# A change to a kernel

A Trainium2 kernel in raw Bass. Each change is traced through the code before it is run; then its result is given, and at the end why.

## The inputs

From the reference program:

~~~python
D_MODEL = 1024
BATCH = 1
SEQ = 256
DEPTH = 2
CHUNK = 64
N_MIXERS = 2
ROPE_THETA = 500000.0
EPS = 1e-6
A_HEADS = 16
A_KV_HEADS = 4
A_HEAD_DIM = 64
A_ROT = A_HEAD_DIM // 4
IDX_HEADS = 8
IDX_DIM = 64
IDX_ROT = IDX_DIM // 4
IDX_TOPK_MAX = 256
IDX_WEIGHT_SCALE = (IDX_HEADS ** -0.5) * (IDX_DIM ** -0.5)
A_QBLK = CHUNK
A_IN = A_HEADS * A_HEAD_DIM + 2 * A_KV_HEADS * A_HEAD_DIM + IDX_HEADS * IDX_DIM + IDX_DIM + IDX_HEADS
B_HEADS = 16
B_NOPE = 64
B_ROPE = 32
B_V = 64
B_Q_LORA = 384
B_KV_LORA = 256
B_QBLK = 128
B_IN = B_Q_LORA + B_KV_LORA + B_ROPE
D_FF = 4 * D_MODEL
N_A = (DEPTH + 1) // 2
N_B = DEPTH // 2
N_META = 16
POOL_WINDOWS = (2, 4, 8, 16)
N_POOL_GROUPS = len(POOL_WINDOWS)
POOL_GROUP = D_MODEL // N_POOL_GROUPS
DIFF_HEAD_DIM = 64
DIFF_HEADS = D_MODEL // (2 * DIFF_HEAD_DIM)
D_FF_2 = 256 * ((8 * D_MODEL // 3 + 255) // 256)
Q_BLOCK = 128
N_POOL_LAYERS = (DEPTH + 1) // 2
N_ATTN_LAYERS = DEPTH // 2
_drawn_inputs = setup_inputs
def setup_inputs(seed=0):
    out = dict(first_inputs(seed))
    for name, value in second_inputs(seed + 1).items():
        if name != "x":
            out[name + "_2"] = value
    return out
def setup_inputs(seed=0):
    import zlib
    import numpy as np
    out = dict(_drawn_inputs(seed))
    spreads = {}
    factors = {'b_q_norm': 8.0,
     'b_kv_norm': 8.0,
     'ffn_norm_post_2': 3.556,
     'mix_norm_post_2': 2.851,
     'attn_lambda_q1_2': 5.519,
     'attn_lambda_k1_2': 5.336,
     'attn_lambda_q2_2': 7.352,
     'attn_subln_2': 5.179}
    for name, (base, spread) in spreads.items():
        noise = np.random.default_rng([zlib.crc32(name.encode()), seed]).standard_normal(out[name].shape)
        drawn = base * np.exp(spread * noise) if base else spread * noise
        out[name] = __import__('jax').numpy.asarray(drawn.astype(out[name].dtype))
    for name, factor in factors.items():
        out[name] = (out[name] * factor).astype(out[name].dtype)
    return out
~~~

## The kernel

This version passes the check below. Parts that the changes do not touch are left out, as marked.

~~~python
from contextlib import ExitStack
import math
import numpy as np
import concourse.bass as bass
from concourse import mybir
F32 = mybir.dt.float32
F32R = mybir.dt.float32r
I32 = mybir.dt.int32
ACT = mybir.ActivationFunctionType
ALU = mybir.AluOpType
AX = mybir.AxisListType
ds = bass.ds
P = 128
D = 1024
KD = D // P
SEQ = 256
META = 16
T2 = SEQ + META
CHUNK = 64
TOPK = 64
EPS = 1e-6
THETA = 500000.0
A_HEADS, A_KV, HD = 16, 4, 64
A_ROT = HD // 4
IDX_HEADS = 8
IDX_SCALE = (IDX_HEADS ** -0.5) * (HD ** -0.5)
A_SCALE = HD ** -0.5
Q_COLS, KV_COLS, QI_COLS = A_HEADS * HD, A_KV * HD, IDX_HEADS * HD
B_HEADS, B_NOPE, B_ROPE, B_V = 16, 64, 32, 64
B_QK = B_NOPE + B_ROPE
# ... lines 31 to 38 left out
DIFF_HEADS = 8
# ... lines 40 to 42 left out
NEG = -1e30
TAKEN = -3e38
SINGLES = [(k, k + 1) for k in range(KD)]
PAIRS = [(k, k + 2) for k in range(0, KD, 2)]
C_ID = 0
C_INVA = C_ID + P
C_INVB = C_INVA + 1
C_RA = C_INVB + 1
C_RB = C_RA + P
C_CHUNK = C_RB + B_QK
C_CAUSAL = C_CHUNK + 2 * SEQ
C_ALL = C_CAUSAL + 2 * T2
# ... lines 55 to 58 left out
GAIN = {}
# ... lines 60 to 107 left out
    def add(self, name, k=1):
        self.n[name] = self.n.get(name, 0) + k
        return self.n[name]
    def get(self, name):
        return self.n.get(name, 0)
class Gemm:
    def __init__(self, name, sizes, units, reader="dve_evac", dmas=None):
        self.name, self.sizes, self.units, self.reader = name, sizes, units, reader
        self.dmas = dmas or [1] * len(sizes)
def plan():
    def mlp(i):
        return [Gemm(f"mlp_up{i}", [KD * 256] * (KF // 2), KF // 2), Gemm(f"mlp_down{i}", [16 * P] * (KD * 2), KD)]
# ... lines 120 to 126 stand in the diff
        Gemm("b_out", [KD * 256] * 4, 4), *mlp(1),
        *ffn(0), Gemm("pool", [8 * 256], 4, "act_evac"), *ffn(1),
        *ffn(2), Gemm("qkv", [KD * 256] * 12, 12), Gemm("w_o", [KD * 256] * 4, 4, "act_evac"), *ffn(3),
    ]
# ... lines 131 to 134 left out
        g.c0, g.u0, g.r0 = chunk, unit, read[g.reader]
        g.before = dict(read)
# ... lines 137 to 143 left out
def two_blocks_kernel(nc, A, consts, window, out):
# ... lines 145 to 147 left out
    with ctx:
        def sb(name, shape, dt=F32):
            return ctx.enter_context(nc.sbuf_tensor(name, shape, dt))
        def sem(name):
            return ctx.enter_context(nc.semaphore(name))
        cursor = [(nc.sbuf_base + 63) // 64 * 64]
        def place(name, shape, dt=F32, offset=None):
            size = 4 * int(np.prod(shape[1:]))
            if offset is None:
                offset = cursor[0]
                cursor[0] += (size + 31) // 32 * 32
                assert cursor[0] <= nc.sbuf_usable_end, name
            return nc.alloc_sbuf_tensor_at(name, shape, dt, offset=offset)
# ... lines 161 to 164 left out
        XH = place("xg_high", [P, KD, T2], F32R)
        XL = place("xg_low", [P, KD, T2], F32R)
        F = place("mixer_out", [P, KD, T2])
        cst = place("constants", [P, C_ALL])
        winv = place("window_inverse", [P, len(WINDOWS), T2])
        ones = place("ones", [P, P])
        eps = place("epsilon", [P, 1])
        gain = place("gains", [P, N_VEC_A + N_VEC_B])
        squares = place("squares", [P, KD, T2])
        sq = [squares[:, 2 * i:2 * i + 2] for i in range(2)]
        sqsum = place("square_sum", [P, T2])
# ... lines 176 to 178 left out
        rstd = place("rstd", [P, T2])
        ta = [place(f"evac_a{i}", [P, 2, T2]) for i in range(2)]
        tb = [place(f"evac_b{i}", [P, 2, T2]) for i in range(2)]
        cosA, sinA, cosB, sinB = (place(n, [P, SEQ]) for n in ("cos_a", "sin_a", "cos_b", "sin_b"))
        lam = place("lambda_cols", [P, 8])
# ... lines 184 to 189 stand in the diff
        region_end = cursor[0]
        sub = [region]
        def alias(name, shape, dt=F32):
            t = place(name, shape, dt, offset=sub[0])
            sub[0] += 4 * int(np.prod(shape[1:]))
            assert sub[0] <= region_end, name
            return t
        Sm = [alias(f"scores{i}", [P, 2, T2]) for i in range(2)]
        Pr = [alias(f"probs{i}", [P, 2, T2]) for i in range(2)]
        PT = [alias(f"probs_T{i}", [P, 4, P]) for i in range(2)]
        O = alias("attn_out", [P, 2, D])
        per_layer = sub[0]
        qA = alias("a_q", [P, 8, SEQ])
        kA = alias("a_k", [P, 2, SEQ])
# ... lines 204 to 210 stand in the diff
        top8 = alias("a_top8", [P, 8])
        sub[0] = per_layer
        qB = alias("b_q", [P, B_HEADS, SEQ])
        kB = alias("b_k", [P, B_HEADS, SEQ])
# ... lines 215 to 240 left out
        vF = F
        ident = cst[:, C_ID:C_ID + P]
        rotA, rotB = cst[:, C_RA:C_RA + P], cst[0:B_QK, C_RB:C_RB + B_QK]
        acc = [ctx.enter_context(nc.psum_tensor(f"acc{i}", [P, 2, 512], F32)) for i in range(2)]
        sp = [ctx.enter_context(nc.psum_tensor(f"spare{i}", [P, 2, 512], F32)) for i in range(2)]
        normps = sp[1][:, 1]
        rstd2 = place("rstd_second", [P, T2])
        names = """x_in meta_in vec_in const_in window_in pos_in lambda_in w_landed0 w_landed1 w_high w_low w_used
# ... lines 249 to 255 stand in the diff
        block = ctx.enter_context(nc.Block())
        @block.sync
        def _(sp_):
            def load_chunk(c, src, it=None, per=0, parts=None):
                if c >= 2 or it is not None:
                    sp_.wait_ge(S["w_low"], at(c - 1, it, per))
                dst = raw[c % 2]
                if parts is None:
                    k, n = src.shape[1], src.shape[2]
                    sp_.dma_start(dst[:, 0:k * n].rearrange("p (k n) -> p k n", k=k), src)\
                        .then_inc(S[f"w_landed{c % 2}"], 16)
                else:
                    k = src.shape[1]
                    wide = sum(n for _, n in parts)
                    v = dst[:, 0:k * wide].rearrange("p (k n) -> p k n", k=k)
                    o = 0
                    for j, (col, n) in enumerate(parts):
                        sp_.dma_start(v[:, :, o:o + n], src[:, :, col:col + n])\
                            .then_inc(S[f"w_landed{c % 2}"], 16)
                        o += n
# ... lines 276 to 301 left out
            for i in range(2):
                sp_.dma_start(xrows[:, i], A["x"][0, i * P:(i + 1) * P, :]).then_inc(S["x_in"], 16)
            w = rows(A["a_w_in"][0])
            c, qi0 = G["a_in"].c0, Q_COLS + 2 * KV_COLS
# ... lines 306 to 317 stand in the diff
            for j, (a, b) in enumerate(((0, 256), (256, 512), (512, 672))):
                load_chunk(G["b_in"].c0 + j, w[:, :, a:b])
            straight("q_up", A["b_w_q_up"][0], 4 * B_QK)
            for j in range(4):
                c = G["kv_up"].c0 + j
                sp_.wait_ge(S["w_low"], c - 1)
# ... lines 324 to 344 left out
        def _(pool):
            pool.memset(ones[:], 1.0)
            pool.memset(eps[:], EPS).then_inc(S["ones_set"], 1)
# ... lines 348 to 352 left out
        def _(pe):
            n = Counts()
            def begin(g, but=0):
                for name, value in g.before.items():
                    if value:
                        pe.wait_ge(S[name], value - (but if name == "dve_evac" else 0))
            def wait_unit(g, j, it=None, per=0):
                if j >= 2:
                    pe.wait_ge(S[g.reader], at(g.r0 + j - 1, it, per))
            def three(dst, high_w, low_w, high, low, first, last):
                pe.matmul(dst, high_w, high, start=first, stop=False)
                pe.matmul(dst, high_w, low, start=False, stop=False)
# ... lines 365 to 382 stand in the diff
                            w, rows_ = tiles(c, k, m)
                        ins = three(acc[u % 2][0:rows_, m, 0:T], *w, XH[:, k, T0:T0 + T], XL[:, k, T0:T0 + T],
                                    k == 0, k == KD - 1)
                ins.then_inc(S["w_used"], 1)
            def xg_waits(groups):
                waits = [None] * KD
                for a, b in groups:
                    waits[a] = (S["xg_ready"], n.add("xg_ready"))
                return waits
# ... lines 392 to 395 left out
            def turn_rope(g, j, rows_, tiles, rot):
                u = g.u0 + j
                pe.wait_ge(S["dve_evac"], g.r0 + j + 1)
                pe.matmul(sp[0][0:rows_, u % 2, 0:tiles * SEQ], rot, ta[u % 2][0:rows_, 0:tiles, 0:SEQ],
                          start=True, stop=True).then_inc(S["rope_turned"], 1)
            def down(g, T, K, chunks):
                kc = K // chunks
                def unit(j, it=None):
# ... lines 404 to 406 left out
                    for q in range(chunks):
                        c = g.c0 + j * chunks + q
                        pe.wait_ge(S["w_low"], at(c + 1, it, 2 * chunks))
# ... lines 410 to 415 left out
                        ins.then_inc(S["w_used"], 1)
# ... lines 417 to 440 left out
            def turn_v(g, tiles, token_tiles, src=vF):
                pe.wait_ge(S["dve_evac"], g.r0 + g.units)
                done = n.get("v_ready")
                q = 0
                for t0, nt in token_tiles:
                    for first in range(0, tiles, 4):
                        if q >= 4:
                            pe.wait_ge(S["v_ready"], done + q - 3)
                        for m in range(first, min(first + 4, tiles)):
                            ins = pe.transpose(sp[(q // 2) % 2][0:nt, q % 2, (m - first) * P:(m - first + 1) * P],
                                               src[:, m, t0:t0 + nt], ident)
                        ins.then_inc(S["v_turned"], 1)
                        q += 1
                pe.wait_ge(S["v_ready"], n.add("v_ready", q))
            def attention(pieces, scores, prob_tiles, values, probs_by):
# ... lines 456 to 470 left out
                def make_out(p):
# ... lines 472 to 474 left out
                    tiles = prob_tiles(pieces[p][0])
# ... lines 476 to 495 left out
            def turn_out(signal, value):
                pe.wait_ge(S[signal], value)
# ... lines 498 to 514 left out
                pe.transpose(sp[1][:, j, 0:rows_], vec_rows[j][:, :], ident[0:rows_, 0:rows_])
            for k in range(KD):
                ins = pe.transpose(sp[0][:, 0, k * META:(k + 1) * META], meta_rows[:, k * P:(k + 1) * P],
                                   ident[0:META, 0:META])
            ins.then_inc(S["vec_turned"], 1)
# ... lines 520 to 564 stand in the diff
                      lambda i, m, c, kt, nk: vA[:, kt, (2 * (m // 4) + c) * HD:(2 * (m // 4) + c + 1) * HD],
                      "exp_done")
            turn_out("o_read", n.get("o_read"))
            g = G["a_out"]
            for j in range(4):
                wide(g, j, META, SEQ, oT_waits() if j == 0 else None)
# ... lines 571 to 573 left out
            wide(g, 0, META, SEQ, xg_waits(SINGLES))
# ... lines 575 to 581 left out
            def latent_unit(g, j, last, tiles, k0, KK, rows_, it=None):
# ... lines 583 to 588 left out
                ins.then_inc(S["w_used" if last else "part_full"], 1)
# ... lines 590 to 593 left out
            for j in range(8):
                c = g.c0 + j // 2
                if j % 2 == 0:
                    pe.wait_ge(S["w_low"], c + 1)
# ... lines 598 to 612 left out
            for j in range(8):
# ... lines 614 to 616 left out
                def keys(u, c=c):
# ... lines 618 to 686 left out
        def unit_full(g, j):
            if g.name in ("q_up", "kv_up", "pool"):
                per_chunk = g.units // len(g.sizes)
                if j % per_chunk < per_chunk - 1:
                    done = {"q_up": 0, "kv_up": 4, "pool": 8}[g.name]
                    return S["part_full"], done + j // per_chunk * (per_chunk - 1) + j % per_chunk + 1
                return S["w_used"], g.c0 + j // per_chunk + 1
            chunks = len(g.sizes) // g.units
            return S["w_used"], g.c0 + (j + 1) * chunks
        @block.scalar
        def _(act):
            n = Counts()
            def link(ins):
                ins.then_inc(S["act_step"], 1)
                act.wait_ge(S["act_step"], n.add("act_step"))
            def split(c, it=None, per=0):
                if c >= N_CHUNKS:
                    return
                act.wait_ge(S[f"w_landed{c % 2}"], at(LANDED[c], it, 8 * per))
                if c >= 2:
                    act.wait_ge(S["w_used"], at(c - 1, it, per))
                act.activation(whi[c % 2][:, 0:SIZES[c]], raw[c % 2][:, 0:SIZES[c]], ACT.Copy).then_inc(S["w_high"], 1)
            def high_parts(a, b, gcol, T0, T, src):
                for k in range(a, b):
                    ins = act.activation(XH[:, k, T0:T0 + T], src[:, k, T0:T0 + T], ACT.Identity,
                                         scale=gain[:, gcol + k:gcol + k + 1])
                ins.then_inc(S["xg_high"], 1)
            def make_squares(a, b, T0, T, width, src):
                act.activation(squares[:, a:b, 0:T], src[:, a:b, T0:T0 + T], ACT.Square,
                               scale=width ** -0.5).then_inc(S["sq_made"], 1)
            def xg(gcol, T0, T, waits=(1, 1, 1, 1), high=True):
                for (a, b), k in zip(PAIRS, waits):
# ... lines 719 to 729 left out
            def residual(g, gcol, then):
                for j in range(4):
                    if j < 3:
                        split(g.c0 + j + 2)
                    act.wait_ge(S["dve_evac"], g.r0 + j + 1)
                    make_squares(2 * j, 2 * j + 2, META, SEQ, D, X)
                n.add("squares")
                act.wait_ge(S["w_used"], g.c0 + 4)
# ... lines 738 to 747 stand in the diff
                def unit(j, it=None):
                    last = j == g.units - 1
                    if not last:
                        split(g.c0 + j + 2, it, 2)
                    par = j % 2
                    act.wait_ge(S["dve_evac"], at(g.r0 + j + 1, it, 2))
                    act.activation(tb[par][:, :, 0:SEQ], ta[par][:, :, 0:SEQ], ACT.Square).then_inc(S["act_step"], 1)
# ... lines 755 to 773 left out
                def unit(j, it=None):
# ... lines 775 to 778 left out
                    act.wait_ge(S["dve_evac"], at(g.r0 + j + 1, it, 2))
                    if gcol is not None:
# ... lines 781 to 783 left out
                        act.activation(dst, src, ACT.Identity, scale=sc).then_inc(S["xg_high"], 1)
# ... lines 785 to 795 left out
            def post_unit(g, j, dst, bank, gcols, T, sq0, it=None, per=0):
                sem_, value = unit_full(g, j)
# ... lines 798 to 803 left out
                act.activation(sq[par][:, 0:len(dst), 0:T], bank[:, 0:len(dst), 0:T], ACT.Square,
                               scale=D ** -0.5).then_inc(S["act_evac"], 1)
# ... lines 806 to 844 left out
            def copy_v(dst):
                for q, (pieces, d) in enumerate(dst):
                    act.wait_ge(S["v_turned"], n.add("v_turned"))
                    act.activation(d, pieces, ACT.Copy).then_inc(S["v_ready"], 1)
            def attention(pieces, keys, slots, outs):
                s0, t0, o0 = n.get("s_read"), n.get("pt_full"), n.get("o_full")
                def exps(p):
# ... lines 852 to 854 left out
                    nk = keys(pieces[p][0])
                    for c in range(2):
                        ins = act.activation(Pr[p % 2][:, c, 0:nk], Sm[p % 2][:, c, 0:nk], ACT.Exp,
                                             bias=rowneg[:, p % 4, c:c + 1], accum_out=rowsum[:, p % 4, c:c + 1])
# ... lines 859 to 891 left out
            act.dma_start(cst[:, 0:C_RA], consts[:, 0:C_RA]).then_inc(S["ident_in"], 16)
# ... lines 893 to 902 left out
            act.dma_start(cst[:, C_RA:], consts[:, C_RA:]).then_inc(S["const_in"], 16)
# ... lines 904 to 908 left out
            for r, (sn, hf) in enumerate(((sinA, half[0]), (sinB, half[1]))):
                act.wait_ge(S["angle_ready"], r + 1)
                act.activation(sn[:], ang[r][:], ACT.Sin)
                act.activation(hf[:], ang[r][:], ACT.Sin, scale=0.5).then_inc(S["half_ready"], 1)
            act.preload_act_table_set("natural_log_exp_and_others")
            split(0)
            act.wait_ge(S["gain_ready"], 2)
            xg(GAIN["attn_norm"], META, SEQ, (4, 0, 0, 0))
            split(1)
# ... lines 918 to 934 stand in the diff
            mlp(0, GAIN["attn_norm"] + KD)
            g = G["b_in"]
            root(SEQ)
            split(g.c0 + 2)
# ... lines 939 to 943 left out
            root(SEQ)
            for j in range(4):
                split(G["q_up"].c0 + j + 2)
                if j == 0:
# ... lines 948 to 953 stand in the diff
            residual(G["b_out"], GAIN["mlp_norm"] + KD, G["mlp_up1"].c0 + 1)
            mlp(1, None)
            root(SEQ)
            PRE = GAIN["ffn_norm_pre_2"]
# ... lines 958 to 969 left out
            for j in range(4):
                sem_, value = unit_full(g, j)
                act.wait_ge(sem_, value)
                bank = acc[(g.u0 + j) % 2]
                for m in range(2):
                    k = 2 * j + m
                    ins = act.activation(ta[j % 2][:, m, :], bank[:, m, 0:T2], ACT.Identity,
                                         scale=gain[:, GAIN["pool_scale_2"] + k:GAIN["pool_scale_2"] + k + 1],
                                         bias=gain[:, GAIN["pool_b_2"] + k:GAIN["pool_b_2"] + k + 1])
                ins.then_inc(S["act_evac"], 1)
                act.wait_ge(S["act_evac"], g.r0 + j + 1)
# ... lines 981 to 985 left out
                act.wait_ge(S["sq_read"], n.get("squares") - 2)
                act.activation(sq[par][:], ta[j % 2][:], ACT.Square, scale=D ** -0.5).then_inc(S["sq_made"], 1)
# ... lines 988 to 1002 left out
            pieces = [(i, h) for h in range(DIFF_HEADS) for i in range(2)]
# ... lines 1004 to 1034 left out
        def _(dve):
# ... lines 1036 to 1038 left out
            def link(ins):
                ins.then_inc(S["dve_step"], 1)
                dve.wait_ge(S["dve_step"], n.add("dve_step"))
            def split(c, it=None, per=0):
                if c >= N_CHUNKS:
                    return
                dve.wait_ge(S["w_high"], at(c + 1, it, per))
                s = slice(0, SIZES[c])
                dve.tensor_tensor(wlo[c % 2][:, s], raw[c % 2][:, s], whi[c % 2][:, s].bitcast(F32), ALU.subtract)\
                    .then_inc(S["w_low"], 1)
            def unit_wait(g, j, it=None, per=0):
                sem_, value = unit_full(g, j)
                dve.wait_ge(sem_, at(value, it, per))
            def across(v, tiles):
                return v.unsqueeze(1).to_broadcast([v.shape[0], tiles, v.shape[1]])
# ... lines 1054 to 1096 left out
            def newton(dst, g_, v, s):
                link(dve.scalar_tensor_tensor(s, g_, -0.5, v, ALU.mult, ALU.mult))
                link(dve.tensor_tensor(s, s, g_, ALU.mult))
                link(dve.scalar_tensor_tensor(dst, s, 1.5, g_, ALU.add, ALU.mult))
            def scaled(g, j, dst, rows_, tiles, r, T, it=None, per=0):
                unit_wait(g, j, it, per)
                return dve.tensor_tensor(dst, acc[(g.u0 + j) % 2][0:rows_, 0:tiles, 0:T],
                                         across(r[0:rows_, 0:T], tiles), ALU.mult)
            def rope(u, rows_, tiles, cos, sin, dst, last=None):
                dve.wait_ge(S["rope_turned"], n.add("rope_turned"))
                x = ta[u % 2][0:rows_, 0:tiles, 0:SEQ]
                turned = sp[0][0:rows_, u % 2, 0:tiles * SEQ].rearrange("p (k t) -> p k t", k=tiles)
                dve.tensor_tensor(tb[0][0:rows_, 0:tiles, 0:SEQ], x, across(cos[0:rows_], tiles), ALU.mult)
                link(dve.tensor_tensor(tb[1][0:rows_, 0:tiles, 0:SEQ], turned, across(sin[0:rows_], tiles), ALU.mult))
                ins = dve.tensor_tensor(dst, tb[0][0:rows_, 0:tiles, 0:SEQ], tb[1][0:rows_, 0:tiles, 0:SEQ], ALU.add)
                if last:
                    ins.then_inc(S[last], 1)
                    dve.wait_ge(S[last], n.add(last))
                else:
                    link(ins)
            def rope_unit(g, j, rows_, tiles, r):
                scaled(g, j, ta[(g.u0 + j) % 2][0:rows_, 0:tiles, 0:SEQ], rows_, tiles, r, SEQ)\
                    .then_inc(S["dve_evac"], 1)
                dve.wait_ge(S["dve_evac"], g.r0 + j + 1)
# ... lines 1121 to 1126 left out
                    dve.tensor_tensor(x, x, acc[(g.u0 + j) % 2][:, :, 0:SEQ], ALU.add).then_inc(S["dve_evac"], 1)
# ... lines 1128 to 1131 left out
            def mlp(layer, gcol):
# ... lines 1133 to 1162 left out
                def down_unit(j, it=None):
# ... lines 1164 to 1166 left out
                    sem_, value = unit_full(g, j)
# ... lines 1168 to 1205 left out
            def ffn(i, T0, T, signal="x_ready", gcol=None):
                g = G[f"ffn_up{i}"]
                def pair(j, it=None, first=False, last=False):
# ... lines 1209 to 1220 left out
                    dve.tensor_tensor(a, acc[(g.u0 + j + 1) % 2][:, :, 0:T], q, ALU.mult).then_inc(S["dve_evac"], 1)
# ... lines 1222 to 1243 left out
                def unit(j, it=None):
                    if j < KD - 1:
                        split(g.c0 + j + 2, it, 2)
                    dve.wait_ge(S["act_evac"], at(g.r0 + j + 1, it, 2))
# ... lines 1248 to 1253 left out
                        unit(j, it)
                for j in range(KD - 2, KD):
                    unit(j)
                n.add("squares", KD)
# ... lines 1258 to 1264 stand in the diff
                    nk = keys(i)
                    s = Sm[p % 2][:, :, 0:nk]
                    dve.wait_ge(S["s_full"], s0 + p + 1)
                    if p >= 2:
                        dve.wait_ge(S["exp_done"], e0 + p - 1)
                    link(dve.scalar_tensor_tensor(s, sp[p % 2][:, :, 0:nk], scale, across(mask(i), 2), ALU.mult,
                                                  ALU.add))
                    dve.tensor_reduce(rowneg[:, p % 4], s, AX.X, ALU.max, negate=True).then_inc(S["s_read"], 1)
                N = len(pieces)
# ... lines 1274 to 1279 stand in the diff
                        outs(p - 3, *pieces[p - 3], o0)
                n.add("s_full", N)
                n.add("exp_done", N)
                n.add("o_full", N)
            def outs_of(heads):
                def outs(p, i, m, o0):
                    link(dve.reciprocal(rowinv[:, p % 4], rowsum[:, p % 4]))
                    dve.wait_ge(S["o_full"], o0 + p + 1)
                    dst = heads(O[:, i, :], m)
                    src = acc[1][:, p % 2, 0:2 * HD].rearrange("p (c d) -> p c d", c=2)
                    dve.tensor_tensor(dst, src, rowinv[:, p % 4].unsqueeze(2).to_broadcast([P, 2, HD]), ALU.mult)\
                        .then_inc(S["o_read"], 1)
                return outs
# ... lines 1293 to 1316 left out
            for i in range(2):
                for h in range(2):
                    dve.wait_ge(S["xrow_turned"], 2 * i + h + 1)
                    dve.tensor_copy(X[:, 4 * h:4 * h + 4, META + i * P:META + (i + 1) * P],
                                    acc[i][:, h, :].rearrange("p (k t) -> p k t", k=4)).then_inc(S["x_ready"], 1)
                    n.add("x_ready")
            dve.wait_ge(S["vec_turned"], 1)
            for j, (a, k) in enumerate(((0, N_VEC_A), (N_VEC_A, N_VEC_B))):
                dve.tensor_copy(gain[:, a:a + k], sp[1][:, j, 0:k]).then_inc(S["gain_ready"], 1)
# ... lines 1326 to 1342 left out
            link(dve.tensor_scalar(gain[:, sub_:sub_ + 1], gain[:, sub_:sub_ + 1], 1.0 - LAMBDA_INIT, None, ALU.mult))
            g = G["a_in"]
            variance(SEQ)
            dve.wait_ge(S["lam_exp"], 1)
# ... lines 1347 to 1377 stand in the diff
                        score[:, i, 0:nk]
                    ins = dve.scalar_tensor_tensor(score[:, i, 0:nk], Sm[q % 2][:, c, 0:nk],
                                                   wiA[:, i, 2 * m + c:2 * m + c + 1], add_to, ALU.mult, ALU.add)
                    if c == 0:
# ... lines 1382 to 1400 stand in the diff
            g = G["b_in"]
            variance(SEQ)
            refine(rstd, SEQ)
            for j in range(2):
                scaled(g, j, F[:, 2 * j:2 * j + 2, 0:SEQ], P, 2, rstd, SEQ).then_inc(S["dve_evac"], 1)
                split(g.c0 + j + 2)
            split(g.c0 + 4)
            unit_wait(g, 2)
# ... lines 1409 to 1412 left out
            dve.tensor_tensor(ta[u % 2][0:B_QK, 0, 0:SEQ], acc[u % 2][0:B_QK, 1, 0:SEQ], rstd[0:B_QK, 0:SEQ],
                              ALU.mult).then_inc(S["dve_evac"], 1)
# ... lines 1415 to 1436 left out
            for j in range(8):
                if j % 2 == 0:
                    h = 2 * j
                    unit_wait(g, j)
                    bank = acc[(g.u0 + j) % 2][0:B_NOPE].rearrange("p m (h t) -> p (m h) t", h=2)
                    dve.tensor_tensor(kB[0:B_NOPE, h:h + 4, :], bank, across(rstd2[0:B_NOPE, 0:SEQ], 4), ALU.mult)\
                        .then_inc(S["dve_evac"], 1)
                else:
# ... lines 1445 to 1452 stand in the diff
            variance(SEQ)
            refine(rstd, SEQ)
            def normed(dst, gcol, T0, T, k):
                return dve.scalar_tensor_tensor(dst, X[:, k, T0:T0 + T], gain[:, gcol + k:gcol + k + 1], rstd[:, 0:T],
# ... lines 1457 to 1476 left out
            def pool_low(j):
                dve.wait_ge(S["xg_high"], n.add("xg_high"))
                t = (slice(None), slice(2 * j, 2 * j + 2))
                dve.tensor_tensor(XL[t], dfP[t], XH[t].bitcast(F32), ALU.subtract).then_inc(S["xg_ready"], 1)
# ... lines 1481 to 1518 left out
                dve.tensor_tensor(dst, src, across(r, 2), ALU.mult).then_inc(S["dve_evac"], 1)
                split(g.c0 + j + 2)
            pieces = [(i, h) for h in range(DIFF_HEADS) for i in range(2)]
            def difference(p, e0):
                i = pieces[p][0]
                nk = (i + 1) * P + META
# ... lines 1525 to 1578 left out
~~~

## The check

Each version is built for the chip and then run in the instruction-level simulator with its race detector on. The run must end, and the outputs must be finite and agree with the reference within bounds. A version can fail by a data race, a semaphore race, a deadlock, NaN or inf, wrong values, a read of memory that it has not written, or a refusal by the build. The simulator fills memory that was never written with NaN and refuses most reads of bytes that still belong to an earlier tile.

## Change 1, to the kernel above

~~~diff
--- before.py
+++ after.py
@@ -120,7 +120,8 @@
     def ffn(i):
         return [Gemm(f"ffn_up{i}", [KD * 256] * KF2, KF2), Gemm(f"ffn_down{i}", [KF2 * P] * KD, KD, "act_evac")]
     gemms = [
-        Gemm("a_in", [KD * 256] * 2 + [KD * 136] + [KD * 256] * 6, 9, dmas=[1, 1, 3, 4, 4, 4, 4, 1, 1]),
+        Gemm("a_in", [KD * 256] * 2 + [KD * P] + [KD * (KV_COLS + IDX_HEADS)] + [KD * 256] * 5, 9,
+             dmas=[1, 1, 2, 2, 1, 4, 4, 4, 4]),
         Gemm("a_out", [KD * 256] * 4, 4), *mlp(0),
         Gemm("b_in", [KD * 256] * 2 + [KD * 160], 3),
         Gemm("q_up", [KQL * 4 * B_QK] * 4, 8), Gemm("kv_up", [KKV * 4 * P] * 4, 8, dmas=[2 * KKV] * 4),
@@ -184,6 +185,8 @@
         rowsum = place("row_sums", [P, 4, 2])
         rowneg = place("row_neg_max", [P, 4, 2])
         rowinv = place("row_inverse", [P, 4, 2])
+        tokvar, tokguess, tokstep, tokrstd = (place(n, [P, 2]) for n in ("token_variance", "token_guess",
+                                                                         "token_step", "token_rstd"))
         region = cursor[0]
         HH = place("hidden_high", [P, KF * SEQ], F32R)
         HL = place("hidden_low", [P, KF * SEQ], F32R)
@@ -204,7 +207,6 @@
         vA = alias("a_v", [P, 2, KV_COLS])
         qiA = alias("a_qi", [P, 4, SEQ])
         kiA = alias("a_ki", [P, SEQ])
-        wiF = alias("a_wi_features", [P, SEQ])
         wiA = alias("a_wi", [P, 2, IDX_HEADS])
         score = alias("a_score", [P, 2, SEQ])
         hide = alias("a_hide", [P, 2, SEQ])
@@ -249,7 +251,7 @@
             dve_evac act_evac part_full ones_set ident_in gain_ready xrow_turned vec_turned x_ready xg_high
             xg_ready sq_made sq_read norm_sum log_made guess_made dve_step act_step hid_high hid_ready
             gate_silu rope_turned kr_ready kr_spread angle_ready half_ready lam_ready lam_exp v_turned
-            v_ready wi_in wi_turned wi_ready idx_full idx_relu idx_read s_full s_read exp_done probs_ready
+            v_ready rope_raw rope_read ki_ready sel_ready idx_full idx_relu idx_read s_full s_read exp_done probs_ready
             pt_full pt_ready o_full o_read o_all o_turned oT_high oT_ready q_ready c_var c_guess pool_ready
             y_ready y_turned y_rows out_done""".split()
         S = {n: sem(n) for n in names}
@@ -306,12 +308,12 @@
             ki0 = qi0 + QI_COLS
             for j in range(2):
                 load_chunk(c + j, w[:, :, qi0 + 256 * j:qi0 + 256 * (j + 1)])
-            load_chunk(c + 2, w, parts=[(ki0, HD), (ki0, HD), (ki0 + HD, IDX_HEADS)])
+            load_chunk(c + 2, w, parts=[(ki0, HD), (ki0, HD)])
+            load_chunk(c + 3, w, parts=[(Q_COLS + KV_COLS, KV_COLS), (ki0 + HD, IDX_HEADS)])
+            load_chunk(c + 4, w[:, :, Q_COLS:Q_COLS + KV_COLS])
             for j in range(4):
                 h = 8 * (j // 2) + 2 * (j % 2)
-                load_chunk(c + 3 + j, w, parts=[(x * HD, HD) for x in (h, h + 4, h + 1, h + 5)])
-            load_chunk(c + 7, w[:, :, Q_COLS:Q_COLS + KV_COLS])
-            load_chunk(c + 8, w[:, :, Q_COLS + KV_COLS:Q_COLS + 2 * KV_COLS])
+                load_chunk(c + 5 + j, w, parts=[(x * HD, HD) for x in (h, h + 4, h + 1, h + 5)])
             straight("a_out", A["a_w_out"][0], 256)
             mlp(0)
             w = rows(A["b_w_in"][0])
@@ -365,18 +367,24 @@
                 return pe.matmul(dst, low_w, high, start=False, stop=last)
             def cols(c, a, b):
                 return whi[c % 2][:, a:b], wlo[c % 2][:, a:b]
-            def sum_squares(T, groups):
+            def sum_squares(T, groups, tokens=False):
                 pe.wait_ge(S["sq_read"], n.add("sq_read", groups))
+                if tokens:
+                    for i in range(2):
+                        pe.matmul(sp[1][:, 0, i:i + 1], sqsum[:, i * P:(i + 1) * P], ones[:, 0:1],
+                                  start=True, stop=True)
                 pe.matmul(normps[:, 0:T], ones[:], sqsum[:, 0:T], start=True, stop=True)\
                     .then_inc(S["norm_sum"], 1)
-            def wide(g, j, T0, T, ready=None, it=None, per=0, tiles=None):
+            def wide(g, j, T0, T, ready=None, it=None, per=0, tiles=None, M=2, between=None):
                 c, u = g.c0 + j, g.u0 + j
                 pe.wait_ge(S["w_low"], at(c + 1, it, per))
                 wait_unit(g, j, it, per)
                 for k in range(KD):
                     if ready is not None and ready[k] is not None:
                         pe.wait_ge(*ready[k])
-                    for m in range(2):
+                    if between and k in between:
+                        between[k]()
+                    for m in range(M):
                         if tiles is None:
                             w, rows_ = cols(c, k * 256 + m * P, k * 256 + (m + 1) * P), P
                         else:
@@ -520,45 +528,63 @@
             g = G["a_in"]
             pe.wait_ge(S["const_in"], 16)
             pe.wait_ge(S["ones_set"], 1)
-            wide(g, 0, META, SEQ, xg_waits(PAIRS))
-            sum_squares(SEQ, 1)
-            wide(g, 1, META, SEQ)
-            turn_rope(g, 0, P, 2, rotA)
-            def key_and_weights(c, k, m):
-                a = k * 136 + m * P
-                return cols(c, a, a + (P if m == 0 else IDX_HEADS)), (P if m == 0 else IDX_HEADS)
-            wide(g, 2, META, SEQ, tiles=key_and_weights)
-            turn_rope(g, 1, P, 2, rotA)
-            for j in range(3, 7):
-                wide(g, j, META, SEQ)
-                turn_rope(g, j - 1, P, 1 if j == 3 else 2, rotA)
-            wide(g, 7, META, SEQ)
-            turn_rope(g, 6, P, 2, rotA)
-            wide(g, 8, META, SEQ)
-            turn_rope(g, 7, P, 2, rotA)
-            pe.wait_ge(S["wi_in"], 1)
-            for i in range(2):
-                ins = pe.transpose(sp[1][:, 0, i * IDX_HEADS:(i + 1) * IDX_HEADS],
-                                   wiF[0:IDX_HEADS, i * P:(i + 1) * P], ident[0:IDX_HEADS, 0:IDX_HEADS])
-            ins.then_inc(S["wi_turned"], 1)
-            pe.wait_ge(S["q_ready"], n.add("q_ready"))
-            turn_v(g, 2, [(0, P), (P, P)])
-            for q in range(8):
+            def turn_raw(r, u, tiles):
+                pe.wait_ge(S["rope_raw"], r + 1)
+                if r >= 2:
+                    pe.wait_ge(S["rope_read"], r - 1)
+                pe.matmul(sp[0][:, r % 2, 0:tiles * SEQ], rotA, ta[r % 2][:, 0:tiles, 0:SEQ], start=True, stop=True)\
+                    .then_inc(S["rope_turned"], 1)
+            def index_logits(q):
                 i, m = q // 4, q % 4
-                if q == 1:
-                    pe.wait_ge(S["wi_ready"], 1)
-                if q >= 2:
-                    pe.wait_ge(S["idx_relu"], q - 1)
+                if q == 0:
+                    pe.wait_ge(S["ki_ready"], 1)
+                else:
+                    pe.wait_ge(S["idx_relu"], q)
                 for c in range(2):
                     r = slice(c * HD, (c + 1) * HD)
-                    ins = pe.matmul(sp[q % 2][:, c, 0:(i + 1) * P], qiA[r, m, i * P:(i + 1) * P],
+                    ins = pe.matmul(sp[1][:, c, 0:(i + 1) * P], qiA[r, m, i * P:(i + 1) * P],
                                     kiA[r, 0:(i + 1) * P], start=True, stop=True)
                 ins.then_inc(S["idx_full"], 1)
+            def key_twice(c, k, m):
+                return cols(c, k * P, (k + 1) * P), P
+            def values_by_token(j):
+                c, u, wide_ = g.c0 + j, g.u0 + j, KV_COLS + IDX_HEADS
+                pe.wait_ge(S["w_low"], c + 1)
+                wait_unit(g, j)
+                for i in range(2):
+                    t = slice(META + i * P, META + (i + 1) * P)
+                    for k in range(KD):
+                        if i == 0 and k == 4:
+                            turn_raw(2, 2, 1)
+                        hw, lw = cols(c, k * wide_, (k + 1) * wide_)
+                        dst = acc[u % 2][:, i, 0:wide_]
+                        pe.matmul(dst, XH[:, k, t], hw, start=k == 0, stop=False)
+                        pe.matmul(dst, XH[:, k, t], lw, start=False, stop=False)
+                        ins = pe.matmul(dst, XL[:, k, t], hw, start=False, stop=k == KD - 1)
+                ins.then_inc(S["w_used"], 1)
+            wide(g, 0, META, SEQ, xg_waits(PAIRS))
+            sum_squares(SEQ, 1, tokens=True)
+            wide(g, 1, META, SEQ, between={4: lambda: turn_raw(0, 0, 2)})
+            wide(g, 2, META, SEQ, tiles=key_twice, M=1, between={6: lambda: turn_raw(1, 1, 2)})
+            values_by_token(3)
+            wide(g, 4, META, SEQ)
+            index_logits(0)
+            pe.wait_ge(S["v_ready"], n.add("v_ready"))
+            wide(g, 5, META, SEQ, between={4: lambda: turn_raw(3, 4, 2), 6: lambda: index_logits(1)})
+            index_logits(2)
+            wide(g, 6, META, SEQ, between={4: lambda: turn_raw(4, 5, 2), 6: lambda: index_logits(3)})
+            index_logits(4)
+            wide(g, 7, META, SEQ, between={4: lambda: turn_raw(5, 6, 2), 6: lambda: index_logits(5)})
+            index_logits(6)
+            wide(g, 8, META, SEQ, between={4: lambda: turn_raw(6, 7, 2), 6: lambda: index_logits(7)})
+            turn_raw(7, 8, 2)
+            n.add("rope_turned", 8)
+            pe.wait_ge(S["q_ready"], n.add("q_ready"))
             pe.wait_ge(S["idx_relu"], 8)
             def halves(i):
                 return [(c, k * P, P) for c in range(2) for k in range(i + 1)]
             begin(G["a_out"])
-            attention([(i, m) for m in range(8) for i in range(2)],
+            attention([(i, m) for i in range(2) for m in range(8)],
                       lambda i, m: [(qA[c * HD:(c + 1) * HD, m, i * P:(i + 1) * P],
                                      kA[c * HD:(c + 1) * HD, m // 4, 0:(i + 1) * P]) for c in range(2)],
                       halves,
@@ -738,10 +764,14 @@
                 for a, b in PAIRS:
                     high_parts(a, b, gcol, META, SEQ, X)
                 split(then)
-            def root(T):
+            def root(T, tokens=False):
                 act.wait_ge(S["norm_sum"], n.add("norm_sum"))
+                if tokens:
+                    act.activation(tokguess[:], sp[1][:, 0, 0:2], ACT.Ln, bias=eps[:])
                 act.activation(guess[:, 0:T], normps[:, 0:T], ACT.Ln, bias=eps[:]).then_inc(S["log_made"], 1)
                 act.wait_ge(S["log_made"], n.add("log_made"))
+                if tokens:
+                    act.activation(tokguess[:], tokguess[:], ACT.Exp, scale=-0.5)
                 act.activation(guess[:, 0:T], guess[:, 0:T], ACT.Exp, scale=-0.5).then_inc(S["guess_made"], 1)
             def mlp(layer, gcol):
                 g = G[f"mlp_up{layer}"]
@@ -918,17 +948,38 @@
             act.wait_ge(S["lam_ready"], 1)
             act.activation(lam[:, 2:4], lam[:, 0:2], ACT.Exp).then_inc(S["lam_exp"], 1)
             g = G["a_in"]
-            root(SEQ)
-            for j in range(9):
-                split(g.c0 + j + 2)
-            copy_v([(sp[0][:, i, 0:KV_COLS], vA[:, i, :]) for i in range(2)])
-            for q in range(8):
+            root(SEQ, tokens=True)
+            def rope_copy(r, j, tiles):
+                sem_, value = unit_full(g, j)
+                act.wait_ge(sem_, value)
+                if r >= 2:
+                    act.wait_ge(S["rope_turned"], r - 1)
+                act.activation(ta[r % 2][:, 0:tiles, 0:SEQ], acc[(g.u0 + j) % 2][:, 0:tiles, 0:SEQ], ACT.Copy)\
+                    .then_inc(S["rope_raw"], 1)
+            def index_relu(q):
                 act.wait_ge(S["idx_full"], q + 1)
                 if q >= 2:
                     act.wait_ge(S["idx_read"], q - 1)
                 nk = (q // 4 + 1) * P
-                act.activation(Sm[q % 2][:, :, 0:nk], sp[q % 2][:, :, 0:nk], ACT.Relu).then_inc(S["idx_relu"], 1)
-            pieces = [(i, m) for m in range(8) for i in range(2)]
+                act.activation(Sm[q % 2][:, :, 0:nk], sp[1][:, :, 0:nk], ACT.Relu).then_inc(S["idx_relu"], 1)
+            for j in range(3):
+                split(g.c0 + j + 2)
+                rope_copy(j, j, 1 if j == 2 else 2)
+            split(g.c0 + 5)
+            sem_, value = unit_full(g, 3)
+            act.wait_ge(sem_, value)
+            act.wait_ge(S["dve_evac"], g.r0 + 4)
+            for i in range(2):
+                ins = act.activation(vA[:, i, :], acc[(g.u0 + 3) % 2][:, i, 0:KV_COLS], ACT.Identity,
+                                     scale=tokrstd[:, i:i + 1])
+            ins.then_inc(S["v_ready"], 1)
+            for j in range(4, 9):
+                split(g.c0 + j + 2)
+                rope_copy(j - 1, j, 2)
+                if j < 8:
+                    index_relu(2 * j - 8)
+                    index_relu(2 * j - 7)
+            pieces = [(i, m) for i in range(2) for m in range(8)]
             attention(pieces, lambda i: (i + 1) * P, lambda i: [(0, 2 * (i + 1), P)], None)
             out_high()
             residual(G["a_out"], GAIN["mlp_norm"], G["mlp_up0"].c0 + 1)
@@ -948,6 +999,7 @@
                     root(SEQ)
             for j in range(4):
                 split(G["kv_up"].c0 + j + 2)
+            pieces = [(i, m) for m in range(8) for i in range(2)]
             copy_v([(sp[i][:, h, :], vB[:, i, h * 512:(h + 1) * 512]) for i in range(2) for h in range(2)])
             attention(pieces, lambda i: (i + 1) * P, lambda i: [(0, 2 * (i + 1), P)], None)
             out_high()
@@ -1258,7 +1310,7 @@
                 variance(T)
                 refine(rstd, T)
                 post_norm(T0, T, signal, gcol)
-            def attention(pieces, scale, keys, mask, outs, combine=None):
+            def attention(pieces, scale, keys, mask, outs, combine=None, beside=None):
                 s0, e0, o0 = n.get("s_full"), n.get("exp_done"), n.get("o_full")
                 def scores(p):
                     i = pieces[p][0]
@@ -1274,6 +1326,8 @@
                 for p in range(N + 3):
                     if p < N:
                         scores(p)
+                    if beside:
+                        beside(p)
                     if combine and 1 <= p <= N:
                         combine(p - 1, e0)
                     if outs and p >= 3:
@@ -1347,31 +1401,24 @@
             link(dve.tensor_tensor(lam[:, 4:5], lam[:, 3:4], lam[:, 2:3], ALU.subtract))
             link(dve.tensor_scalar(lam[:, 5:6], lam[:, 4:5], LAMBDA_INIT, None, ALU.subtract))
             refine(rstd, SEQ)
-            kinds = [(qiA[:, 0:2], 2), (qiA[:, 2:4], 2), (kiA[:].unsqueeze(1), 1)] + \
-                    [(qA[:, 2 * j:2 * j + 2], 2) for j in range(4)] + [(kA[:], 2)]
-            for j in range(9):
-                if j == 8:
-                    scaled(g, 8, vF[:, 0:2, 0:SEQ], P, 2, rstd, SEQ).then_inc(S["dve_evac"], 1)
-                elif j == 2:
-                    unit_wait(g, 2)
-                    dve.scalar_tensor_tensor(wiF[0:IDX_HEADS, :], acc[(g.u0 + 2) % 2][0:IDX_HEADS, 1, 0:SEQ],
-                                             IDX_SCALE, rstd[0:IDX_HEADS, 0:SEQ], ALU.mult, ALU.mult)\
-                        .then_inc(S["wi_in"], 1)
-                    rope_unit(g, 2, P, 1, rstd)
-                else:
-                    rope_unit(g, j, P, kinds[j][1], rstd)
-                split(g.c0 + j + 2)
-                if j:
-                    dst, tiles = kinds[j - 1]
-                    rope(j - 1, P, tiles, cosA, sinA, dst, "q_ready" if j == 8 else None)
-            for q in range(8):
+            link(dve.tensor_scalar(tokvar[:], sp[1][:, 0, 0:2], EPS, None, ALU.add))
+            newton(tokrstd[:], tokguess[:], tokvar[:], tokstep[:])
+            dve.tensor_tensor(cosA[:], cosA[:], rstd[:, 0:SEQ], ALU.mult)
+            link(dve.tensor_tensor(sinA[:], sinA[:], rstd[:, 0:SEQ], ALU.mult))
+            def times_cos(r, j, tiles):
+                unit_wait(g, j)
+                dve.tensor_tensor(tb[r % 2][:, 0:tiles, 0:SEQ], acc[(g.u0 + j) % 2][:, 0:tiles, 0:SEQ],
+                                  across(cosA[:], tiles), ALU.mult).then_inc(S["dve_evac"], 1)
+            def add_turned(r, tiles, dst):
+                dve.wait_ge(S["rope_turned"], r + 1)
+                part = squares[:, 0:tiles, 0:SEQ]
+                dve.tensor_tensor(part, sp[0][:, r % 2, 0:tiles * SEQ].rearrange("p (k t) -> p k t", k=tiles),
+                                  across(sinA[:], tiles), ALU.mult).then_inc(S["rope_read"], 1)
+                dve.wait_ge(S["rope_read"], r + 1)
+                return dve.tensor_tensor(dst, tb[r % 2][:, 0:tiles, 0:SEQ], part, ALU.add)
+            def index_score(q):
                 i, m = q // 4, q % 4
                 nk = (i + 1) * P
-                if q == 0:
-                    dve.wait_ge(S["wi_turned"], 1)
-                    dve.tensor_copy(wiA[:], sp[1][:, 0, 0:2 * IDX_HEADS].rearrange("p (i h) -> p i h", i=2))\
-                        .then_inc(S["wi_ready"], 1)
-                    dve.wait_ge(S["wi_ready"], 1)
                 dve.wait_ge(S["idx_relu"], q + 1)
                 for c in range(2):
                     add_to = cst[:, C_CHUNK + i * SEQ:C_CHUNK + i * SEQ + nk] if m == 0 and c == 0 else \
@@ -1382,19 +1429,64 @@
                         link(ins)
                 ins.then_inc(S["idx_read"], 1)
                 dve.wait_ge(S["idx_read"], q + 1)
-            for i in range(2):
+            def select(i, a, b):
                 s = score[:, i, 0:(i + 1) * P]
-                for _ in range(TOPK // 8):
+                for _ in range(a, b):
                     link(dve.max(top8[:], s))
                     link(dve.match_replace(s, top8[:], s, TAKEN))
-                link(dve.tensor_scalar(hide[:, i, 0:(i + 1) * P], s, TAKEN / 2, NEG, ALU.is_gt, ALU.mult))
-            pieces = [(i, m) for m in range(8) for i in range(2)]
-            def beside(o, m):
+                if b == TOPK // 8:
+                    link(dve.tensor_scalar(hide[:, i, 0:(i + 1) * P], s, TAKEN / 2, NEG, ALU.is_gt, ALU.mult))
+            times_cos(0, 0, 2)
+            split(g.c0 + 2)
+            add_turned(0, 2, qiA[:, 0:2])
+            times_cos(1, 1, 2)
+            split(g.c0 + 3)
+            add_turned(1, 2, qiA[:, 2:4])
+            times_cos(2, 2, 1)
+            split(g.c0 + 4)
+            add_turned(2, 1, kiA[:].unsqueeze(1)).then_inc(S["ki_ready"], 1)
+            unit_wait(g, 3)
+            for i in range(2):
+                ins = dve.tensor_scalar(wiA[:, i, :], acc[(g.u0 + 3) % 2][:, i, KV_COLS:KV_COLS + IDX_HEADS],
+                                        tokrstd[:, i:i + 1], IDX_SCALE, ALU.mult, ALU.mult)
+            ins.then_inc(S["dve_evac"], 1)
+            dve.wait_ge(S["dve_evac"], g.r0 + 4)
+            split(g.c0 + 5)
+            times_cos(3, 4, 2)
+            split(g.c0 + 6)
+            index_score(0)
+            add_turned(3, 2, kA[:])
+            index_score(1)
+            times_cos(4, 5, 2)
+            split(g.c0 + 7)
+            index_score(2)
+            add_turned(4, 2, qA[:, 0:2])
+            index_score(3)
+            times_cos(5, 6, 2)
+            split(g.c0 + 8)
+            index_score(4)
+            add_turned(5, 2, qA[:, 2:4])
+            index_score(5)
+            times_cos(6, 7, 2)
+            split(g.c0 + 9)
+            index_score(6)
+            add_turned(6, 2, qA[:, 4:6])
+            index_score(7)
+            select(0, 0, 2)
+            times_cos(7, 8, 2)
+            add_turned(7, 2, qA[:, 6:8]).then_inc(S["q_ready"], 1)
+            dve.wait_ge(S["q_ready"], n.add("q_ready"))
+            n.add("rope_turned", 8)
+            select(0, 2, TOPK // 8)
+            split(g.c0 + 10)
+            pieces = [(i, m) for i in range(2) for m in range(8)]
+            def side_by_side(o, m):
                 return o[:, 2 * m * HD:(2 * m + 2) * HD].rearrange("p (c d) -> p c d", c=2)
             def four_apart(o, m):
                 eight = o[:, 512 * (m // 4):512 * (m // 4 + 1)].rearrange("p (c r d) -> p c r d", c=2, r=4)
                 return eight[:, :, m % 4]
-            attention(pieces, A_SCALE, lambda i: (i + 1) * P, lambda i: hide[:, i, 0:(i + 1) * P], outs_of(four_apart))
+            attention(pieces, A_SCALE, lambda i: (i + 1) * P, lambda i: hide[:, i, 0:(i + 1) * P], outs_of(four_apart),
+                      beside=lambda p: select(1, p, p + 1) if p < TOPK // 8 else None)
             out_low()
             residual(G["a_out"], GAIN["mlp_norm"], G["mlp_up0"].c0 + 1)
             mlp(0, GAIN["attn_norm"] + KD)
@@ -1445,8 +1537,9 @@
                     m = j - 1
                     scaled(g, j, vF[:, m:m + 2, 0:SEQ], P, 2, rstd2, SEQ).then_inc(S["dve_evac"], 1)
                     split(g.c0 + j // 2 + 2)
+            pieces = [(i, m) for m in range(8) for i in range(2)]
             attention(pieces, B_SCALE, lambda i: (i + 1) * P,
-                      lambda i: cst[:, C_CHUNK + i * SEQ:C_CHUNK + i * SEQ + (i + 1) * P], outs_of(beside))
+                      lambda i: cst[:, C_CHUNK + i * SEQ:C_CHUNK + i * SEQ + (i + 1) * P], outs_of(side_by_side))
             out_low()
             residual(G["b_out"], GAIN["mlp_norm"] + KD, G["mlp_up1"].c0 + 1)
             mlp(1, None)
~~~

### Trace

**Step 1, the hunks.**
- plan: `a_in` chunks become qi, qi, key twice (KD*128), V plus index weights (KD*264), K, then four Q. `dmas` changes.
- place: four [P,2] tiles are added, 32 bytes each; the alias `wiF` goes.
- names: `wi_*` out; `rope_raw`, `rope_read`, `ki_ready`, `sel_ready` in.
- sync: the loads are reordered to match.
- PE helpers: `tokens` columns in sp[1] bank 0; `M` and `between` in `wide`.
- PE body: `turn_raw` (sp[0], ta), `index_logits` (sp[1]), `values_by_token` (acc).
- ACT: token root, `rope_copy`, `index_relu`, V evacuation, pieces order.
- DVE: cosA and sinA scaled in place, `times_cos` (tb), `add_turned` (squares), `select` split in pieces, `beside`.
- Layer B: only a renamed function and `pieces` set again.

**Step 2, chunks.** Sizes are 2+1+1+5 = 9, matching 9 units. DMA counts [1,1,2,2,1,4,4,4,4] match two plain loads, two parts, two parts, one load, and four loads of four parts. V is KD*264 = 2112 elements, above 2048. Does it fit `raw`? The passing kernel holds `ffn_down` chunks of KF2*P = 22*128 = 2816, so it fits. `values_by_token` takes `k * wide_` with 264, the same pitch `load_chunk` wrote.

**Step 3, space.** 128 bytes are added to the fixed area, and the total cannot be formed from the printed lines. Removing `wiF` only shortens an alias chain.

**Step 4, token variance.** `sqsum[:, i*P:(i+1)*P]` is stationary and `ones[:, 0:1]` moving, giving [128 tokens, 1] in sp[1] bank 0. Each has `start=True`. The second clears the bank's bits but not its data (the Trainium skill's page on PSUM), and neither accumulates, so both columns survive. The gain rows there earlier were read before `gain_ready` 2, which ACT awaits before `xg`, and PE awaits `xg_ready`. ACT's token Ln precedes the Ln that raises `log_made`, and its Exp precedes `guess_made`. DVE uses `tokguess` after `refine`, whose body is left out and which needs the same guess. Newton gets var + EPS and links each step.

**Step 5, scaled tables.** rope(x)*rstd equals x*(cos*rstd) + rot(x)*(sin*rstd), because rstd is per token and equal on all partitions. The link on the sinA product completes after the cosA product on the same in-order engine. Layer B uses cosB.

**Step 6, does PE overwrite acc while ACT still copies it?** `wait_unit` covers only `dve_evac`. Run by hand:
- wide 2 (acc[0]): `turn_raw(0)` in wide 1 awaited `rope_raw` 1.
- unit 3 (acc[1]): `turn_raw(1)` in wide 2 awaited 2.
- wide 4: `turn_raw(2)` inside unit 3 awaited 3.
- wide 5: `v_ready` 1 covers ACT's V read, and `dve_evac` r0+4 covers wiA.
- wide 6, 7, 8: turns 3, 4 and 5 awaited `rope_raw` 4, 5, 6.
- `a_out`: turns 6 and 7 awaited 7 and 8; `dve_evac` totals 9 (eight `times_cos`, one wiA).

Every overwrite is ordered.

**Step 7, ta, sp[0], tb, squares.** `rope_copy` r waits `rope_turned` >= r-1, meaning turn r-2 is done. `turn_raw` r waits `rope_read` >= r-1, meaning bank r%2 was read. In `add_turned`, `wait_ge(S["rope_read"], r + 1)` follows an instruction later than `times_cos`, so both tb and `part` are complete. The next write of `part` follows its read on DVE. ACT next writes squares in `residual`, after `dve_evac` of `a_out`. Whether ta aliases a startup buffer lies in left-out lines.

**Step 8, ACT and DVE both read acc[u] after the same `w_used`.** `rope_copy(0)` and `times_cos(0)` may overlap in one bank. The skill's PSUM page says that two reads by different engines can collide on silicon. There is no write between them, so no value order is at stake. The passing `root` reads `normps` after `norm_sum`, and DVE's `variance` is placed to need the same sum; its body is left out. Whether the simulator's detector flags read with read is not stated in the skill. This remains an open risk.

**Step 9, deadlock, first trips.** ACT: split(2) needs w_used 1; copy 0; split(3) needs w_used 2, and wide 1 needs `rope_raw` 1, already given. split(4) needs w_used 3, and wide 2 needs `rope_raw` 2, given. Copy 2 needs `rope_turned` 1. split(5) needs w_used 4; unit 3 needs w_low 4, `rope_raw` 3 and `rope_read` 1. DVE gives the last in `add_turned(0)`, after split(2) with w_high 3. DVE's split(4) needs w_high 5, which ACT issues before copy 2. DVE gives `ki_ready` after turn 2, then `dve_evac` 4, then ACT gives `v_ready`.

**Step 10, middle and last trips.** In wide 5, turn 3 needs `rope_raw` 4 (ACT, before `index_relu(0)`), and logits 1 needs `idx_relu` 1. ACT's `index_relu(1)` needs idx_full 2, given there. DVE's split(7) needs w_high 8, after w_used 6. Wide 8 needs w_low 9, `dve_evac` 7, `rope_raw` 7, `rope_read` 5 and `idx_relu` 7; all come earlier. `index_relu(7)` needs `idx_read` 6, DVE's `index_score(5)`. The last turn needs `rope_raw` 8 and `rope_read` 6. Splits run 2 to 10 on both engines, so no cycle appears.

**Step 11, index path.** One sp[1] is used for every q. PE waits `idx_relu` >= q, so the two banks are free. Sm[q%2] is guarded by `idx_read` >= q-1. ACT's last sp[1] read before logits 0 precedes `ki_ready` through `rope_raw`. wiA is awaited at r0+4 before `index_score(0)`.

**Step 12, select.** `select(0, 0, 2)` and `select(0, 2, 8)` make eight rounds, and hide[0] is written before attention. Pieces now run i = 0 for p = 0..7, then i = 1. `beside(7)` ends with b = 8 and writes hide[1], linked; `scores(8)` reads it next. All three engines use the i-major order, and ACT and DVE restore m-major before layer B.

**Step 13, removed waits and counters.** `turn_v` for layer A goes with both `copy_v` counts of `v_turned`, so B starts at 0 on both sides. PE's `v_ready` count is 1, and ACT raised it once. `rope_turned` stands at 8 for DVE, as before. PE keeps `q_ready` and `idx_relu` 8 before scores reuse sp[0] and sp[1].

**Step 14, operands.** V has 264 fp32 columns in one 512 bank, and each i has its own bank. `tokrstd[:, i:i+1]` is a [P,1] scale on token partitions, matching the output rows. Turns and logits inside an open group use other banks.

**Step 15, weighing.** No failure follows from the printed lines. The riskiest new access is ACT's extra read of acc, closed against PE's overwrite by `pe.wait_ge(S["rope_raw"], r + 1)`. The residue is the shared-bank read and unseen startup aliases. The forecast is a pass.

Verdict before the run: it passes the check (chance of passing: 77 in 100).

### Result

The version failed with a data race.

~~~text
PsumBankConflict: PSUM bank conflict (core 0): DVE READ(acc0) and the earlier Activation READ(acc0) both use PSUM bank 0, partitions 0-31, and nothing orders them: the earlier instruction is Activation instruction #46 and engine DVE is only synchronized with Activation instructions through #44.
Prior Instruction I-7014 : ACT Activation wait:S[w_used]>=1 out=[dt.float32@evac_a0_70_set:[[544, 128], [272, 2], [1, 256]]] in=[dt.float32@acc0_set:[[1024, 128], [512, 2], [1, 256]], 0, 1, 0] func=ActivationFunctionType.Copy  update:S[rope_raw]++1
Current Instruction I-8944 : DVE TensorTensor wait:S[w_used]>=1 out=[dt.float32@evac_b0_72_set:[[544, 128], [272, 2], [1, 256]]] in=[dt.float32@acc0_set:[[1024, 128], [512, 2], [1, 256]], dt.float32@cos_a_74_set:[[256, 128], [0, 2], [1, 256]]] op=AluOpType.mult  update:S[dve_evac]++1
~~~

## Trying a fix

Step 8 left this pair open: `rope_copy(0)`, Activation #46, and `times_cos(0)` both read acc0 after `w_used` 1. DVE knows Activation only through #44. Each `times_cos` needs the copy's `rope_raw` increment; waiting there covers all eight pairs.

~~~diff
--- before.py
+++ after.py
@@ -1407,4 +1407,5 @@
             link(dve.tensor_tensor(sinA[:], sinA[:], rstd[:, 0:SEQ], ALU.mult))
             def times_cos(r, j, tiles):
+                dve.wait_ge(S["rope_raw"], r + 1)
                 unit_wait(g, j)
                 dve.tensor_tensor(tb[r % 2][:, 0:tiles, 0:SEQ], acc[(g.u0 + j) % 2][:, 0:tiles, 0:SEQ],
~~~

`rope_raw` r+1 completes the copy before the product reads its bank, for all eight turns. No cycle appears: copy r needs turn r-2 and earlier scores, never product r. Later increments come from the same ACT queue, so the count is safe. Unit 3 already orders ACT after `dve_evac`. The hidden risk is `part` in `squares`: the first two final adds have no wait before the next product overwrites it on DVE. Chance of passing: 77 in 100.

The patched version failed with a data race.

~~~text
RaceCondition: Single-core race (core 0)
WRITE(squares_64) without proper synchronization with prior op READ(squares_64) which is DVE instruction #63, but this WRITE is only synchronized with DVE instructions through #62.
Prior Instruction I-8951 : DVE TensorTensor wait:S[rope_read]>=1 out=[dt.float32@a_qi_98_set:[[1024, 128], [1, 512]]] in=[dt.float32@evac_b0_72_set:[[544, 128], [272, 2], [1, 256]], dt.float32@squares_64_set:[[2176, 128], [272, 2], [1, 256]]] op=AluOpType.add 
Current Instruction I-8958 : DVE TensorTensor wait:S[rope_turned]>=2 out=[dt.float32@squares_64_set:[[2176, 128], [272, 2], [1, 256]]] in=[dt.float32@spare0_set+512:[[1024, 128], [1, 512]], dt.float32@sin_a_75_set:[[256, 128], [0, 2], [1, 256]]] op=AluOpType.mult  update:S[rope_read]++1
~~~

### A second try, on top of the first

The run shows that the bank conflict is gone and that a fault behind it now shows. In `add_turned(0, 2, qiA[:, 0:2])` the last `tensor_tensor`, DVE #63, reads `part`, which is `squares[:, 0:tiles, 0:SEQ]`. `add_turned(1, ...)`, I-8958, writes those bytes again. Its waits reach DVE only through #62: `rope_turned` 2 needs turn 1, which follows no completion of #63. The change's fixed `part` set this off; `add_turned(2, ...)` repeats it, and later calls have score links between. A repair must separate neighbouring reads and writes. Alternating pairs of columns does so for every r: before r+2 reuses a pair, the wait for `rope_read` r+2 in call r+1 covers the add of r, as it already does for `tb[r % 2]`.

~~~diff
--- before.py
+++ after.py
@@ -1413,5 +1413,5 @@
             def add_turned(r, tiles, dst):
                 dve.wait_ge(S["rope_turned"], r + 1)
-                part = squares[:, 0:tiles, 0:SEQ]
+                part = squares[:, 2 * (r % 2):2 * (r % 2) + tiles, 0:SEQ]
                 dve.tensor_tensor(part, sp[0][:, r % 2, 0:tiles * SEQ].rearrange("p (k t) -> p k t", k=tiles),
                                   across(sinA[:], tiles), ALU.mult).then_inc(S["rope_read"], 1)
~~~

Neighbouring turns now use columns 0-1 and 2-3 of `squares`, which has eight, so no space or count changes. Reuse two turns later follows a `rope_read` wait that covers the old read. Columns 2-3 should be as free as columns 0-1 were, since the norm's sum is finished by then, though its reading lines are left out. `tb`, `ta` and `Sm` have covering waits in the printed lines. Later code, chiefly the reordered attention, has not yet run. Chance of passing: 80 in 100.

The patched version passed the check.

The run confirms that both patches together pass; the patched version was not run on a chip. The `rope_raw` wait cures the bank conflict, because ACT's read now ends before DVE's begins. It also fixes which read comes first: DVE's product of a turn now always waits for ACT's copy of that turn, even where the product could have run first. Alternating two pairs of columns of `squares` cures the second race without a new wait. No run reported the pair in `add_turned(2, ...)` by itself.

## Why change 1 failed

The first rule is on the Trainium skill's PSUM page: two engines may not access one bank and quadrant at once, reads against reads included. If the two reads overlap on a chip, the results can be wrong: the page measured `PSUM_COLLISION` and wrong data. The second run's rule is the race detector's: it does not take queue order alone as protecting a DVE instruction's read from a later DVE instruction's write. The run does not show whether a chip would go wrong there, where `times_cos` and `split` stand between the read and the write. Before the change only DVE evacuated `acc` here, and `rope` waited for its final add.

The trace in hindsight. Step 8 found the exact pair, said that two reads can collide, and left it as an open risk. Its false sentence is "There is no write between them, so no value order is at stake." Two reads that collide can return wrong values without any write.

The change itself held a contrast that step 8 did not use. For unit 3, ACT executes `act.wait_ge(S["dve_evac"], g.r0 + 4)` before filling `vA`, so DVE's `wiA` read is finished first. No such wait stood between `rope_copy` and `times_cos`.

Step 15 named ACT's extra read as the riskiest access and kept the shared-bank read as a residue, yet wrote "No failure follows from the printed lines." The PE wait for `rope_raw` that it cited orders ACT's read against PE's overwrite and says nothing about DVE's read, so the step should have forecast a failure by data race.

Step 7 missed the second fault: "The next write of `part` follows its read on DVE." That is program order only. The step had checked that the add's inputs were complete, but not that the add itself had finished before the next call wrote `part`.

To carry over. When a change gives a PSUM bank a second engine, look for a wait, or a chain of waits through other engines, between the two engines' accesses to each bank and quadrant; a shared wait on the producer does not order them, and a read against a read is a conflict. When it reuses a scratch buffer on one engine, look also for a wait that covers the last read before the next write of the same bytes.
